# Splitting of the second column range of the first two weight tiles: low halves moved from the vector engine to the pool engine, high halves regrouped on the scalar engine

A Trainium2 kernel in raw Bass, reviewed for correctness before it was run.

## The reference

~~~python
import jax, jax.numpy as jnp
from jax import lax
import numpy as np
D_MODEL = 1024
BATCH = 1
SEQ = 512
DEPTH = 2
CHUNK = 64
LN_EPS = 1e-5
GMLP_HEADS = 4
GMLP_WIDTH = D_MODEL
GMLP_HEAD_DIM = GMLP_WIDTH // GMLP_HEADS
GMLP_BLOCK = 128
POOL_WINDOWS = (2, 4, 8, 16)
POOL_GROUPS = len(POOL_WINDOWS)
POOL_WIDTH = D_MODEL
POOL_GROUP_DIM = POOL_WIDTH // POOL_GROUPS
EVEN_IN = 3 * GMLP_WIDTH + 2 * POOL_WIDTH
EVEN_MIX = GMLP_WIDTH + POOL_WIDTH
MLA_HEADS = 16
MLA_NOPE = 128
MLA_ROPE = 64
MLA_V = 128
MLA_Q_RANK = 256
MLA_KV_RANK = 128
MLA_WIDTH = MLA_HEADS * MLA_V
ODD_IN = MLA_Q_RANK + MLA_KV_RANK + MLA_ROPE + MLA_WIDTH
ROPE_THETA = 10000.0
Q_BLOCK = 128
ATTN_SCALE = (MLA_NOPE + MLA_ROPE) ** -0.5
DEEPNORM_ALPHA = (2.0 * DEPTH) ** 0.25
DEEPNORM_BETA = (8.0 * DEPTH) ** -0.25
N_EVEN = (DEPTH + 1) // 2
N_ODD = DEPTH // 2
def layer_norm(x, g, b):
    xf = x.astype(jnp.float32)
    mu = jnp.mean(xf, axis=-1, keepdims=True)
    var = jnp.mean(jnp.square(xf - mu), axis=-1, keepdims=True)
    return ((xf - mu) * lax.rsqrt(var + LN_EPS) * g + b).astype(x.dtype)
def rms_norm(x, g):
    xf = x.astype(jnp.float32)
    ms = jnp.mean(jnp.square(xf), axis=-1, keepdims=True)
    return (xf * lax.rsqrt(ms + LN_EPS) * g).astype(x.dtype)
def rope_cos_sin(positions):
    inv = 1.0 / (ROPE_THETA ** (jnp.arange(0, MLA_ROPE, 2, dtype=jnp.float32) / MLA_ROPE))
    ang = positions.astype(jnp.float32)[..., None] * inv
    return jnp.cos(ang), jnp.sin(ang)
def apply_rope(x, cos, sin):
    half = x.shape[-1] // 2
    x1 = x[..., :half].astype(jnp.float32)
    x2 = x[..., half:].astype(jnp.float32)
    return jnp.concatenate([x1 * cos - x2 * sin, x2 * cos + x1 * sin], axis=-1).astype(x.dtype)
def gmlp_spatial_unit(u, v, norm_g, norm_b, ws, bs):
    B, S, _ = u.shape
    nb = S // GMLP_BLOCK
    v = layer_norm(v.reshape(B, S, GMLP_HEADS, GMLP_HEAD_DIM), norm_g, norm_b)
    v = v.reshape(B, nb, GMLP_BLOCK, GMLP_HEADS, GMLP_HEAD_DIM)
    pos_chunk = jnp.arange(GMLP_BLOCK) // CHUNK
    mask = pos_chunk[None, :] <= pos_chunk[:, None]
    w = jnp.where(mask[None], ws, jnp.zeros_like(ws))
    sv = jnp.einsum('hts,bnshd->bnthd', w, v) + bs.T[:, :, None]
    return u * sv.reshape(B, S, GMLP_WIDTH)
def multiscale_pool(xb, pool_w, pool_b, pool_scale):
    B, S, _ = xb.shape
    xg = xb.reshape(B, S, POOL_GROUPS, POOL_GROUP_DIM).astype(jnp.float32)
    cs = jnp.cumsum(xg, axis=1)
    t = jnp.arange(S)
    means = []
    for g, win in enumerate(POOL_WINDOWS):
        csg = cs[:, :, g]
        lagged = jnp.concatenate([jnp.zeros((B, win, POOL_GROUP_DIM), csg.dtype), csg[:, :S - win]], axis=1)
        cnt = jnp.minimum(t + 1, win).astype(jnp.float32)
        means.append((csg - lagged) / cnt[None, :, None])
    pooled = jnp.stack(means, axis=2) - xg
    y = jnp.einsum('bsgd,gde->bsge', pooled.astype(xb.dtype), pool_w).reshape(B, S, POOL_WIDTH)
    return (y + pool_b) * pool_scale
def even_mixer(h, w_in, gmlp_norm_g, gmlp_norm_b, gmlp_ws, gmlp_bs, pool_w, pool_b, pool_scale, w_out):
    proj = h @ w_in
    u, v, z_a, x_b, z_b = jnp.split(proj, [GMLP_WIDTH, 2 * GMLP_WIDTH, 3 * GMLP_WIDTH,
                                           3 * GMLP_WIDTH + POOL_WIDTH], axis=-1)
    a = gmlp_spatial_unit(u, v, gmlp_norm_g, gmlp_norm_b, gmlp_ws, gmlp_bs) * jax.nn.silu(z_a)
    b = multiscale_pool(x_b, pool_w, pool_b, pool_scale) * jax.nn.silu(z_b)
    return jnp.concatenate([a, b], axis=-1) @ w_out
def mla_mixer(h, positions, w_in, q_norm_g, kv_norm_g, w_uq, w_uk, w_uv, w_out):
    B, S, _ = h.shape
    proj = h @ w_in
    q_c, kv_c, k_r, z = jnp.split(proj, [MLA_Q_RANK, MLA_Q_RANK + MLA_KV_RANK,
                                         MLA_Q_RANK + MLA_KV_RANK + MLA_ROPE], axis=-1)
    q_c = rms_norm(q_c, q_norm_g)
    kv_c = rms_norm(kv_c, kv_norm_g)
    q = jnp.einsum('bsr,rhd->bshd', q_c, w_uq)
    q_nope, q_rope = q[..., :MLA_NOPE], q[..., MLA_NOPE:]
    cos, sin = rope_cos_sin(positions)
    q_rope = apply_rope(q_rope, cos[:, :, None, :], sin[:, :, None, :])
    k_rope = apply_rope(k_r, cos, sin)
    q_lat = jnp.einsum('bshd,rhd->bshr', q_nope, w_uk)
    nb = S // Q_BLOCK
    q_lat_b = q_lat.reshape(B, nb, Q_BLOCK, MLA_HEADS, MLA_KV_RANK).transpose(1, 0, 2, 3, 4)
    q_rope_b = q_rope.reshape(B, nb, Q_BLOCK, MLA_HEADS, MLA_ROPE).transpose(1, 0, 2, 3, 4)
    key_chunk = jnp.arange(S) // CHUNK
    def attend_block(args):
        ql, qr, i = args
        s = jnp.einsum('bqhr,bkr->bhqk', ql, kv_c) + jnp.einsum('bqhd,bkd->bhqk', qr, k_rope)
        s = s.astype(jnp.float32) * ATTN_SCALE
        q_chunk = (i * Q_BLOCK + jnp.arange(Q_BLOCK)) // CHUNK
        mask = key_chunk[None, :] <= q_chunk[:, None]
        p = jax.nn.softmax(jnp.where(mask, s, -jnp.inf), axis=-1).astype(kv_c.dtype)
        return jnp.einsum('bhqk,bkr->bqhr', p, kv_c)
    o_lat = lax.map(attend_block, (q_lat_b, q_rope_b, jnp.arange(nb)))
    o_lat = o_lat.transpose(1, 0, 2, 3, 4).reshape(B, S, MLA_HEADS, MLA_KV_RANK)
    o = jnp.einsum('bshr,rhd->bshd', o_lat, w_uv).reshape(B, S, MLA_WIDTH)
    return (o * jax.nn.silu(z)) @ w_out
def first_inputs(seed: int = 0) -> dict:
    key = jax.random.key(seed)
    ks = jax.random.split(key, 24)
    f32 = jnp.float32
    def nrm(k, shape, s):
        return s * jax.random.normal(k, shape, f32)
    x = nrm(ks[0], (BATCH, SEQ, D_MODEL), 1.0)
    c = nrm(ks[1], (BATCH, D_MODEL), 1.0)
    offs = jax.random.randint(ks[2], (BATCH, 1), 0, 4096, dtype=jnp.int32)
    positions = offs + jnp.arange(SEQ, dtype=jnp.int32)[None, :]
    ada_w = nrm(ks[3], (DEPTH, D_MODEL, 3 * D_MODEL), 0.1 * D_MODEL ** -0.5)
    ada_b = nrm(ks[4], (DEPTH, 3 * D_MODEL), 0.01)
    ln_g = 1.0 + nrm(ks[5], (DEPTH, D_MODEL), 0.02)
    ln_b = nrm(ks[6], (DEPTH, D_MODEL), 0.02)
    e_w_in = nrm(ks[7], (N_EVEN, D_MODEL, EVEN_IN), D_MODEL ** -0.5)
    gmlp_norm_g = 1.0 + nrm(ks[8], (N_EVEN, GMLP_HEAD_DIM), 0.02)
    gmlp_norm_b = nrm(ks[9], (N_EVEN, GMLP_HEAD_DIM), 0.02)
    gmlp_ws = nrm(ks[10], (N_EVEN, GMLP_HEADS, GMLP_BLOCK, GMLP_BLOCK), 0.5 * GMLP_BLOCK ** -0.5)
    gmlp_bs = 1.0 + nrm(ks[11], (N_EVEN, GMLP_HEADS, GMLP_BLOCK), 0.02)
    pool_w = nrm(ks[12], (N_EVEN, POOL_GROUPS, POOL_GROUP_DIM, POOL_GROUP_DIM), POOL_GROUP_DIM ** -0.5)
    pool_b = nrm(ks[13], (N_EVEN, POOL_WIDTH), 0.01)
    pool_scale = 1.0 + nrm(ks[14], (N_EVEN, POOL_WIDTH), 0.1)
    e_w_out = nrm(ks[15], (N_EVEN, EVEN_MIX, D_MODEL), DEEPNORM_BETA * EVEN_MIX ** -0.5)
    o_w_in = nrm(ks[16], (N_ODD, D_MODEL, ODD_IN), D_MODEL ** -0.5)
    mla_q_norm_g = 1.0 + nrm(ks[17], (N_ODD, MLA_Q_RANK), 0.02)
    mla_kv_norm_g = 1.0 + nrm(ks[18], (N_ODD, MLA_KV_RANK), 0.02)
    mla_w_uq = nrm(ks[19], (N_ODD, MLA_Q_RANK, MLA_HEADS, MLA_NOPE + MLA_ROPE), MLA_Q_RANK ** -0.5)
    mla_w_uk = nrm(ks[20], (N_ODD, MLA_KV_RANK, MLA_HEADS, MLA_NOPE), MLA_KV_RANK ** -0.5)
    mla_w_uv = nrm(ks[21], (N_ODD, MLA_KV_RANK, MLA_HEADS, MLA_V), MLA_KV_RANK ** -0.5)
    o_w_out = nrm(ks[22], (N_ODD, MLA_WIDTH, D_MODEL), DEEPNORM_BETA * MLA_WIDTH ** -0.5)
    return {"x": x, "c": c, "positions": positions, "ada_w": ada_w, "ada_b": ada_b,
            "ln_g": ln_g, "ln_b": ln_b, "e_w_in": e_w_in, "gmlp_norm_g": gmlp_norm_g,
            "gmlp_norm_b": gmlp_norm_b, "gmlp_ws": gmlp_ws, "gmlp_bs": gmlp_bs,
            "pool_w": pool_w, "pool_b": pool_b, "pool_scale": pool_scale, "e_w_out": e_w_out,
            "o_w_in": o_w_in, "mla_q_norm_g": mla_q_norm_g, "mla_kv_norm_g": mla_kv_norm_g,
            "mla_w_uq": mla_w_uq, "mla_w_uk": mla_w_uk, "mla_w_uv": mla_w_uv, "o_w_out": o_w_out}
def first_block(x, c, positions, ada_w, ada_b, ln_g, ln_b, e_w_in, gmlp_norm_g, gmlp_norm_b,
              gmlp_ws, gmlp_bs, pool_w, pool_b, pool_scale, e_w_out, o_w_in, mla_q_norm_g,
              mla_kv_norm_g, mla_w_uq, mla_w_uk, mla_w_uv, o_w_out):
    cond = jax.nn.silu(c)
    for l in range(DEPTH):
        mod = cond @ ada_w[l] + ada_b[l]
        shift, scale, gate = jnp.split(mod, 3, axis=-1)
        h = x * (1.0 + scale[:, None, :]) + shift[:, None, :]
        if l % 2 == 0:
            e = l // 2
            y = even_mixer(h, e_w_in[e], gmlp_norm_g[e], gmlp_norm_b[e], gmlp_ws[e], gmlp_bs[e],
                           pool_w[e], pool_b[e], pool_scale[e], e_w_out[e])
        else:
            o = l // 2
            y = mla_mixer(h, positions, o_w_in[o], mla_q_norm_g[o], mla_kv_norm_g[o],
                          mla_w_uq[o], mla_w_uk[o], mla_w_uv[o], o_w_out[o])
        x = layer_norm(DEEPNORM_ALPHA * x + (1.0 + gate[:, None, :]) * y, ln_g[l], ln_b[l])
    return x
D_MIX = D_MODEL
D_RET = D_MIX // 2
D_SB = D_MIX - D_RET
RET_HEADS = 4
RET_HEAD_DIM = D_RET // RET_HEADS
SB_HEADS = 8
SB_HEAD_DIM = D_SB // SB_HEADS
ROPE_BASE = 10000.0
EPS = 1e-6
ADA_SCALE = 0.2
SPLIT_SIZES = [D_RET] * 4 + [D_SB] * 4
D_IN = sum(SPLIT_SIZES)
def rms_norm_2(x, g):
    xf = x.astype(jnp.float32)
    return xf * lax.rsqrt(jnp.mean(xf * xf, axis=-1, keepdims=True) + EPS) * g.astype(jnp.float32)
def split_heads(x, n_heads):
    b, s, _ = x.shape
    return x.reshape(b, s, n_heads, -1).transpose(0, 2, 1, 3)
def merge_heads(x):
    b, h, s, d = x.shape
    return x.transpose(0, 2, 1, 3).reshape(b, s, h * d)
def rotary(x, pos):
    half = x.shape[-1] // 2
    inv = ROPE_BASE ** (-jnp.arange(half, dtype=jnp.float32) / half)
    ang = pos[:, None] * inv[None, :]
    cos, sin = jnp.cos(ang), jnp.sin(ang)
    x1, x2 = x[..., :half], x[..., half:]
    return jnp.concatenate([x1 * cos - x2 * sin, x1 * sin + x2 * cos], axis=-1)
def retention(q, k, v):
    b, h, s, d = q.shape
    n = s // CHUNK
    log_gamma = jnp.log1p(-(2.0 ** (-5.0 - jnp.arange(h, dtype=jnp.float32))))
    idx = jnp.arange(CHUNK, dtype=jnp.float32)
    dmask = jnp.exp(jnp.abs(idx[:, None] - idx[None, :])[None] * log_gamma[:, None, None])
    q_dec = jnp.exp((idx + 1.0)[None, :] * log_gamma[:, None])
    k_dec = jnp.exp((CHUNK - 1.0 - idx)[None, :] * log_gamma[:, None])
    chunk_dec = jnp.exp(CHUNK * log_gamma)
    k = k * (d ** -0.5)
    qc = q.reshape(b, h, n, CHUNK, d)
    kc = k.reshape(b, h, n, CHUNK, d)
    vc = v.reshape(b, h, n, CHUNK, v.shape[-1])
    scores = jnp.einsum('bhncd,bhnmd->bhncm', qc, kc) * dmask[None, :, None]
    o_inner = jnp.einsum('bhncm,bhnme->bhnce', scores, vc)
    kv = jnp.einsum('bhnmd,bhnme->nbhde', kc * k_dec[None, :, None, :, None], vc)
    def step(state, kv_i):
        return state * chunk_dec[None, :, None, None] + kv_i, state
    init = jnp.zeros((b, h, d, v.shape[-1]), dtype=kv.dtype)
    _, prev = lax.scan(step, init, kv)
    o_cross = jnp.einsum('bhncd,nbhde->bhnce', qc, prev) * q_dec[None, :, None, :, None]
    o = (o_inner + o_cross).reshape(b, h, s, v.shape[-1])
    mu = jnp.mean(o, axis=-1, keepdims=True)
    var = jnp.mean(jnp.square(o - mu), axis=-1, keepdims=True)
    return (o - mu) * lax.rsqrt(var + EPS)
def stick_breaking(q, k, v):
    b, h, s, d = q.shape
    nb = s // Q_BLOCK
    scale = d ** -0.5
    q_blocks = q.reshape(b, h, nb, Q_BLOCK, d).transpose(2, 0, 1, 3, 4)
    key_pos = jnp.arange(s)
    def block(args):
        qi, bi = args
        t = bi * Q_BLOCK + jnp.arange(Q_BLOCK)
        mask = key_pos[None, :] < t[:, None]
        z = jnp.einsum('bhqd,bhsd->bhqs', qi, k) * scale
        log_beta = jax.nn.log_sigmoid(z)
        log_keep = jnp.where(mask, jax.nn.log_sigmoid(-z), 0.0)
        suffix = lax.cumsum(log_keep, axis=3, reverse=True) - log_keep
        a = jnp.where(mask, jnp.exp(log_beta + suffix), 0.0)
        return jnp.einsum('bhqs,bhse->bhqe', a, v)
    out = lax.map(block, (q_blocks, jnp.arange(nb)))
    return out.transpose(1, 2, 0, 3, 4).reshape(b, h, s, v.shape[-1])
def hybrid_layer(x, c_act, norm_g, w_ada, b_ada, w_in, w_out, pos):
    mod = c_act @ w_ada + b_ada
    shift, scale, gate = jnp.split(mod, 3, axis=-1)
    h = rms_norm_2(x, norm_g) * (1.0 + scale[:, None, :]) + shift[:, None, :]
    proj = h @ w_in
    split_at = [int(i) for i in np.cumsum(SPLIT_SIZES)[:-1]]
    rq, rk, rv, rg, sq, sk, sv, sg = jnp.split(proj, split_at, axis=-1)
    y_ret = retention(rotary(split_heads(rq, RET_HEADS), pos),
                      rotary(split_heads(rk, RET_HEADS), pos),
                      split_heads(rv, RET_HEADS))
    y_ret = merge_heads(y_ret) * jax.nn.silu(rg)
    y_sb = stick_breaking(split_heads(sq, SB_HEADS), split_heads(sk, SB_HEADS),
                          split_heads(sv, SB_HEADS))
    y_sb = merge_heads(y_sb) * jax.nn.silu(sg)
    y = jnp.concatenate([y_ret, y_sb], axis=-1) @ w_out
    return x + gate[:, None, :] * y
def second_inputs(seed: int = 0) -> dict:
    key = jax.random.key(seed)
    ks = jax.random.split(key, 8)
    f32 = jnp.float32
    x = jax.random.normal(ks[0], (BATCH, SEQ, D_MODEL), f32)
    c = jax.random.normal(ks[1], (BATCH, D_MODEL), f32)
    norm_g = 1.0 + 0.02 * jax.random.normal(ks[2], (DEPTH, D_MODEL), f32)
    w_ada = jax.random.normal(ks[3], (DEPTH, D_MODEL, 3 * D_MODEL), f32) * (ADA_SCALE * D_MODEL ** -0.5)
    b_ada = 0.02 * jax.random.normal(ks[4], (DEPTH, 3 * D_MODEL), f32)
    w_in = jax.random.normal(ks[5], (DEPTH, D_MODEL, D_IN), f32) * (D_MODEL ** -0.5)
    w_out = jax.random.normal(ks[6], (DEPTH, D_MIX, D_MODEL), f32) * (D_MIX ** -0.5)
    final_g = 1.0 + 0.02 * jax.random.normal(ks[7], (D_MODEL,), f32)
    return {"x": x, "c": c, "norm_g": norm_g, "w_ada": w_ada, "b_ada": b_ada,
            "w_in": w_in, "w_out": w_out, "final_g": final_g}
def second_block(x, c, norm_g, w_ada, b_ada, w_in, w_out, final_g):
    pos = jnp.arange(x.shape[1], dtype=jnp.float32)
    c_act = jax.nn.silu(c.astype(jnp.float32))
    h = x.astype(jnp.float32)
    for layer in range(DEPTH):
        h = hybrid_layer(h, c_act, norm_g[layer], w_ada[layer], b_ada[layer],
                         w_in[layer], w_out[layer], pos)
    return rms_norm_2(h, final_g).astype(x.dtype)
def setup_inputs(seed=0):
    out = dict(first_inputs(seed))
    for name, value in second_inputs(seed + 1).items():
        if name != "x":
            out[name + "_2"] = value
    return out
def reference(
    x, c, positions, ada_w, ada_b, ln_g, ln_b, e_w_in, gmlp_norm_g, gmlp_norm_b, gmlp_ws,
    gmlp_bs, pool_w, pool_b, pool_scale, e_w_out, o_w_in, mla_q_norm_g, mla_kv_norm_g, mla_w_uq,
    mla_w_uk, mla_w_uv, o_w_out, c_2, norm_g_2, w_ada_2, b_ada_2, w_in_2, w_out_2, final_g_2,
):
    x = first_block(
        x, c, positions, ada_w, ada_b, ln_g, ln_b, e_w_in, gmlp_norm_g, gmlp_norm_b, gmlp_ws,
        gmlp_bs, pool_w, pool_b, pool_scale, e_w_out, o_w_in, mla_q_norm_g, mla_kv_norm_g,
        mla_w_uq, mla_w_uk, mla_w_uv, o_w_out,
    )
    return second_block(
        x, c_2, norm_g_2, w_ada_2, b_ada_2, w_in_2, w_out_2, final_g_2,
    )
_drawn_inputs = setup_inputs
def setup_inputs(seed=0):
    import zlib
    import numpy as np
    out = dict(_drawn_inputs(seed))
    spreads = {}
    factors = {'ada_b': 8.0,
     'gmlp_norm_g': 8.0,
     'gmlp_norm_b': 8.0,
     'gmlp_bs': 8.0,
     'pool_b': 8.0,
     'pool_scale': 4.383,
     'mla_q_norm_g': 8.0,
     'mla_kv_norm_g': 8.0,
     'norm_g_2': 8.0,
     'b_ada_2': 3.576,
     'final_g_2': 2.809}
    for name, (base, spread) in spreads.items():
        noise = np.random.default_rng([zlib.crc32(name.encode()), seed]).standard_normal(out[name].shape)
        drawn = base * np.exp(spread * noise) if base else spread * noise
        out[name] = __import__('jax').numpy.asarray(drawn.astype(out[name].dtype))
    for name, factor in factors.items():
        out[name] = (out[name] * factor).astype(out[name].dtype)
    return out
~~~

## The kernel before

This version passed the check below.

Parts that the change does not touch are left out, as marked.

~~~python
import itertools
from contextlib import ExitStack
import numpy as np
import concourse.bass as bass
from concourse import mybir
F32 = mybir.dt.float32
F32R = mybir.dt.float32r
I32 = mybir.dt.int32
ALU = mybir.AluOpType
ACT = mybir.ActivationFunctionType
AX = mybir.AxisListType
P = 128
D = 1024
S = 512
NB = S // P
DC = D // P
DEPTH = 4
HD = 256
GH = 4
WINDOWS = (2, 4, 8, 16)
PAD = 16
MH = 16
MLA_ROPE = 64
MLA_SCALE = (128 + 64) ** -0.5
ALPHA = (2.0 * 2) ** 0.25
RH = 4
SP_PAIRS = 4
TILE = 2048
HEAD_COLS = 1280
QUARTER = 512
SEC = 8
UNITS = 3 * DEPTH
FOUR_ROUNDS = 6
HALF_BLOCKS = 4
ITEMS = 2 * HALF_BLOCKS + DC - HALF_BLOCKS
MASKED = -1.0e30
INV_2PI = float(1.0 / (2.0 * np.pi))
HALF_PI = float(np.pi / 2)
PI_DOWN = 3.1415925
ROUND = 1.5 * 2.0 ** 23
TWO_PI_PARTS = (6.28125, 0.0019350051879882812, 3.0199159795e-07)
COL = {}
# ... lines 43 to 48 left out
NCOL = _n
MAT = {}
# ... lines 51 to 54 left out
NMAT = _m
DIRECT_PIECES = {(0, 0): (1, 3, 5, 7), (0, 1): (1, 3, 5, 7), (1, 0): (1, 3, 5, 7), (1, 1): ()}
FIRST_BLOCKS = 5
X_PARTS = ((0, 2), (2, 4), (4, 5), (5, 8))
X_PART_OF = {k: i for i, (a, b) in enumerate(X_PARTS) for k in range(a, b)}
GROUPS = ((0,), (1,), (2, 3, 4, 5), (6, 7, 8, 9), (10, 11))
GROUP_OF = {u: g for g, units in enumerate(GROUPS) for u in units}
REDUX_BEHIND = {17: GROUPS[2]}
PIECES_WITH = {}
# ... lines 64 to 68 left out
def plan_steps():
# ... lines 70 to 75 left out
    def begin(late_ada=False, late_low=False, split=True):
        T = st["T"]
# ... lines 78 to 80 left out
    def chunk(kind, T, tmp=True, post=True, cast=False, val=False, **kw):
        C = st["C"]
# ... lines 83 to 197 left out
    T = begin(split=False)
# ... lines 199 to 203 left out
    T = begin(split=False)
# ... lines 205 to 207 left out
    for kind in ("U", "Z", "ZB"):
        for i in range(4):
            T = begin()
# ... lines 211 to 219 left out
    for g in range(4):
        T = begin()
# ... lines 222 to 224 left out
        if g == 3:
            T = begin(late_ada=True)
# ... lines 227 to 233 left out
    for n in range(DC):
        if n > 0:
            T = begin()
# ... lines 237 to 239 left out
    T = begin()
# ... lines 241 to 244 left out
    T = T + 1
    steps.append(dict(op="qkv_squares"))
    after_tile(T)
    for i in range(8):
        T = begin()
# ... lines 250 to 277 left out
    for n in range(DC):
        T = begin()
# ... lines 280 to 282 left out
    for l in (2, 3):
        base = 8 * (l - 2)
        norm = None
        for u in range(8):
            a = u - 1
            T = begin()
# ... lines 289 to 310 left out
            T = begin(late_ada=u == SP_PAIRS, late_low=u == SP_PAIRS) if u > 0 else second
# ... lines 312 to 327 left out
        C = st["C"] + (l == 2)
# ... lines 329 to 331 left out
        T = begin(late_ada=True, late_low=True)
# ... lines 333 to 348 left out
        for i in range(4):
            if i > 0:
                T = begin()
# ... lines 352 to 355 left out
def build(nc, wt, adat, colst, matst, rmatst, xt, pos, wst, bst, poolt, decayt, rot, out):
    steps, totals, tile_done, tmp_owner, redux_chunk, head_tile, spare_tiles = plan_steps()
    NT = totals["T"]
# ... lines 359 to 366 left out
    with ExitStack() as ctx:
        def sem(name):
            return ctx.enter_context(nc.semaphore(name))
# ... lines 370 to 433 left out
        KB = 1024
# ... lines 435 to 515 left out
        bank = ctx.enter_context(nc.psum_tensor("bank", [P, 8, S], F32))
# ... lines 517 to 645 left out
        Z_TILES = [((0, 3, 0),), ((0, 2, 0), (0, 0, 384)), ((0, 1, 0), (1, 1, 256)), ((1, 2, 0), (1, 0, 384)),
                   ((1, 3, 0),)]
        Z_BANKS = [[4, 5, 6, 2, 3]] + [[4, 5, 6, 7, 2]] * (SP_PAIRS - 1)
        Z_AT = {(e, i): (t, c0) for t, tile in enumerate(Z_TILES) for e, i, c0 in tile}
        A_TILES = [((0, 0, 0),), ((0, 1, 0), (0, 3, 384)), ((0, 2, 0), (1, 2, 256)), ((1, 1, 0), (1, 3, 384)),
                   ((1, 0, 0),)]
        SCORE_PLACE = [(1, 0), (1, P), (2, 0), (3, 0)]
        TURN_PLACE = [(4, 0), (4, P), (0, 0), (4, 0)]
        RET_PLACE = [(0, 0), (1, 0), (2, 0), (1, 384)]
# ... lines 655 to 684 left out
        FIRST_COLS = (slice(0, FIRST_BLOCKS * P), slice(FIRST_BLOCKS * P, D))
        FIRST_WEIGHTS = (slice(0, FIRST_BLOCKS * HD), slice(FIRST_BLOCKS * HD, TILE))
        FIRST_K = (range(FIRST_BLOCKS), range(FIRST_BLOCKS, DC))
        FIRST_ORDER = [(part, u, k) for part in range(2) for u in range(2) for k in range(SEC)
# ... lines 689 to 724 left out
        LEFT, RIGHT, ALL = slice(0, S // 2), slice(S // 2, S), slice(0, S)
        HALVES = (LEFT, RIGHT)
        def columns(d):
            return slice(0, NB) if d["half"] is None else slice(2 * d["half"], 2 * d["half"] + 2)
        BLOCK = [(k, tok) for tok in HALVES for k in range(HALF_BLOCKS)] + [(k, ALL) for k in range(HALF_BLOCKS, DC)]
        MIX_ORDER = [4, 5, 6, 7, 0, 1, 2, 3]
        av_parts = av_both[:].rearrange("p b e (x r) -> p b (e x) r", r=64)
        av_high, av_low = av_parts[:, :, 0:4:3, :], av_parts[:, :, 1:3, :]
        H_T_BASE = {1: 0, 2: ITEMS, 3: 2 * ITEMS}
        RET_UNIT = [8 * (r // RH) + SP_PAIRS + r % RH for r in range(2 * RH)]
        HEAD_CHUNK = tile_done[head_tile - 1][1]
        stats = [d for d in steps if d["op"] == "stat_cols"]
        RET_INDEX = {d["stat"]: i for i, d in enumerate(d for d in stats if d["lhs"] == "ret2")}
        RET_STAT = {i: s for s, i in RET_INDEX.items()}
        LEFT_STAT = {(d["border"], d["lhs"]): d["stat"] for d in stats if d["half"] == 0}
        H_BASE = {0: 0, 1: DC, 2: DC + ITEMS, 3: DC + 2 * ITEMS}
        X_NEW = {1: 0, 2: DC}
# ... lines 742 to 744 left out
        Y_CHUNK = {d["g"]: d["C"] for d in kinds if d["kind"] == "Y" and d["e"] == 1}
        AG_CHUNK = {d["g"]: d["C"] for d in kinds if d["kind"] == "AG"}
        PAIRED = [d for d in kinds if d["kind"] == "V" and d["h"] < 2 and d["c"] == 0]
        IN_PAIRS = {d["C"] + c for d in PAIRED for c in range(2)}
        FOURS = {d["C"]: kinds[i:i + 4] for i, d in enumerate(kinds) if (d["kind"], d.get("n", d.get("u"))) in
                 (("QC", 0), ("AQ", 0))}
        IN_FOURS = {C + i for C in FOURS for i in range(4)}
        BORDER_FOUR = dict(zip((1, 2, 3), FOURS.values()))
# ... lines 753 to 755 left out
        FIRST_TURN = {d["l"]: d for d in kinds if d["kind"] == "VT" and d["u"] == 0}
        OUT3_SECOND = next(d for d in kinds if d["kind"] == "OUT3" and d["n"] == 2)
        OUT3_EARLY = 4
        ENTRY_REDUX = next(d["C"] for d in kinds if d["kind"] == "redux" and d["units"] == GROUPS[3])
        QC_CHUNK = min(d["C"] for d in kinds if d["kind"] == "QC")
        XB_LAST = max(d["C"] for d in kinds if d["kind"] == "XB")
        SPLIT_POST = {d["C"]: d["post"] for d in kinds if d["kind"] in ("AQ", "AK", "VT") and d["u"] < SP_PAIRS}
        LAST_IN_HALVES = [d for d in kinds if d.get("halves")]
        HALF_COUNT = {d["C"]: i + 1 for i, d in enumerate(LAST_IN_HALVES)}
# ... lines 765 to 796 left out
        POST_VT_BEFORE = {}
# ... lines 798 to 808 left out
        def _(sp):
            sp.dma_start(cols[:], colst).then_inc(cols_in, 16)
            def weights(T, part):
                c = FIRST_WEIGHTS[part]
                sp.dma_start(w_raw[T][:, c], wt[T, :, c]).then_inc((w_landed if part else first_landed)[T], 16)
            def ada_pair(i, part):
                c = FIRST_COLS[part]
# ... lines 816 to 839 left out
            def load(T):
                if before_in[T] >= 0:
                    sp.wait_ge(w_lo_done, before_in[T] + 1)
                if 2 <= before_in[T] - head_tile <= MH // 2:
                    sp.wait_ge(uv_lo_done, before_in[T] - head_tile - 1)
# ... lines 845 to 851 left out
                n = cols_of[T]
                sp.dma_start(w_raw[wb[T]][:, 0:n], wt[T, :, 0:n]).then_inc(w_landed[wb[T]], 16)
            def pieces(T):
                for q in PIECES_WITH.get(T, ()):
# ... lines 856 to 890 left out
        def _(pe):
# ... lines 892 to 904 left out
            def chunk_pair(d, ks):
                T, C = d["T"], d["C"]
# ... lines 907 to 917 left out
            def fours(l, items):
# ... lines 919 to 923 left out
                if 0 in items:
                    pe.wait_ge(w_lo_done, four[-1]["T"] + 1)
                def product(d, k, tok, start, stop):
                    T, a = d["T"], k * HD + d["sub"] * P
# ... lines 928 to 1022 left out
            def out_part(d):
                T, C = d["T"], d["C"]
                for i in d["part"]:
                    k = MIX_ORDER[i]
                    if i == 0:
                        pe.wait_ge(w_lo_done, T + 1)
                        for c in range(2):
                            wait_taken(pe, BEFORE_IN_BANK[C + c])
# ... lines 1031 to 1037 left out
            def chunk(d, late=False, early=False):
# ... lines 1039 to 1044 left out
                if C == PAIRED[0]["C"]:
                    for pair in PAIRED:
                        pe.wait_ge(w_lo_done, pair["T"] + 1)
                        chunk_pair(pair, FIRST_K[1])
                if C in IN_PAIRS or kind in ("OUT2", "OUT3") and d["n"] < 2:
# ... lines 1050 to 1134 left out
            def first_sums(part, u, bk):
# ... lines 1136 to 1140 left out
                ins.then_inc(first_full, 1)
            def first_blocks():
                pe.wait_ge(first_lo, 1)
                chunk_pair(PAIRED[0], FIRST_K[0])
# ... lines 1145 to 1154 left out
            def head_qr(j):
                T = head_tile + j
                pe.wait_ge(w_lo_done, T + 1)
                if j == 0:
                    pe.wait_ge(qk_lo, 4)
# ... lines 1160 to 1168 left out
            def head_q(t):
                j, e = t // 2, t % 2
                T = head_tile + j
# ... lines 1172 to 1184 left out
            def head_v(j, half):
                T = head_tile + j
# ... lines 1187 to 1256 left out
            for d in steps:
                op = d["op"]
                if op == "tile":
                    if d["T"] >= 2:
                        pe.wait_ge(w_lo_done, d["T"] + 1)
                elif op == "chunk":
                    chunk(d)
# ... lines 1264 to 1270 left out
                elif op == "first_mods":
                    first_mods()
                elif op == "first_blocks":
                    first_blocks()
                elif op == "gain_sums":
                    pe.wait_ge(gain_part_done, 1)
# ... lines 1277 to 1295 left out
                elif op == "out_part":
                    if d["l"] == 3 and d["part"] == (DC - 1,):
                        pe.wait_ge(w_lo_done, OUT3_SECOND["T"] + 1)
                        chunk(OUT3_SECOND, early=True)
                    out_part(d)
# ... lines 1301 to 1345 left out
                elif op == "head":
# ... lines 1347 to 1371 left out
                    if before:
                        head_turn(t - 1, NB - 1)
                        if t == MH:
                            pe.wait_ge(w_lo_done, OUT1_FIRST["T"] + 1)
                            pe.wait_ge(exp_done, NB * MH)
                            pe.wait_ge(t_taken, NB * MH - 1)
# ... lines 1378 to 1438 left out
        def _(act):
            link = chain(act, "act")
            def split_tile(T):
# ... lines 1442 to 1448 left out
                else:
                    wait_tile_done(act, before_in[T])
                act.activation(w_hi[wb[T]][:, 0:n], w_raw[wb[T]][:, 0:n], ACT.Copy).then_inc(w_hi_done, 1)
            def split_first(T, part, signal):
                c = FIRST_WEIGHTS[part]
                act.wait_ge((w_landed if part else first_landed)[T], 16)
                act.activation(w_hi[T][:, c], w_raw[T][:, c], ACT.Copy).then_inc(signal, 1)
            def split_late(T, c):
                act.wait_ge(v_full, 2 * (T - head_tile - 1))
                act.activation(w_hi[wb[T]][:, c], w_raw[wb[T]][:, c], ACT.Copy).then_inc(uv_hi_done, 1)
            def high(l, j):
                k, tok = BLOCK[j]
# ... lines 1461 to 1562 left out
                    dst = v_raw[:]
                elif kind == "AG":
                    g = d["g"]
                    if g >= 2:
                        act.wait_ge(mixf_done, g - 1)
                    func, dst = ACT.Silu, ag[:, g % 2, :]
                act.activation(dst, src, func, scale=scale, bias=bias).then_inc(chunk_taken, 1)
            act.wait_ge(cols_in, 16)
            act.activation(cond[:], col("c", 0, 16), ACT.Silu).then_inc(cond_done, 1)
            split_first(0, 0, first_hi)
            act.wait_ge(rmats_in, 16)
            act.activation(rmats[:, 0:3, :].rearrange("p a b -> p (a b)"), rmats_raw[:, 0:3 * P],
                           ACT.Copy).then_inc(masks_done, 1)
            v_count = 0
            for d in steps:
                op = d["op"]
                if op == "tile":
                    for T in split_with(d["T"]) if d["split"] else ():
                        split_tile(T)
                elif op == "split_ahead":
                    split_tile(d["T"])
                elif op == "first_blocks":
                    split_first(1, 0, first_hi)
                    split_first(0, 1, w_hi_done)
                elif op == "chunk":
                    chunk(d)
                    if d["kind"] == "V":
                        v_count += 1
                        act.wait_ge(v_var_done, v_count)
                        act.activation(v_sd[:], v_mv[:, :, 1], ACT.Sqrt, bias=col("eps", 0)).then_inc(v_sd_done, 1)
                elif op == "stat_cols":
                    c = columns(d)
                    act.wait_ge(stv_done, d["stat"] + 1)
                    act.activation(st_sd[:, c], st_var[:, c], ACT.Sqrt,
                                   bias=eps_ln[:] if d["mean"] else eps_rho[:] if d["lhs"] == "derived" else
                                   col("eps", d["eps"])).then_inc(sts_done, 1)
                elif op == "h" and d["l"] == 0:
                    for k in FIRST_K[d["part"]]:
                        act.wait_ge(first_cols, d["part"] + 1)
                        act.wait_ge(x_landed[X_PART_OF[k]], 16)
                        act.activation(h_hi[:, k, :], x[:, k, :], ACT.Identity, scale=h_scale[:, 0, k:k + 1],
                                       bias=h_shift[:, 0, k:k + 1]).then_inc(h_hi_done, 1)
                    if d["part"] == 1:
                        split_first(1, 1, w_hi_done)
                elif op == "out_add":
                    l, half = d["l"], d["half"]
                    tok = HALVES[half]
                    act.wait_ge(sums_done, l + 1)
                    for c in d["last"]:
                        if half == 0:
                            act.wait_ge(left_done, HALF_COUNT[c["C"]])
                        else:
                            act.wait_ge(post_done, c["post"])
                        dst = sqr if c["n"] == DC - 1 else sum1
                        act.activation(dst[:, tok], x[:, c["n"], tok], ACT.Square).then_inc(last_sq, 1)
                elif op == "blocks":
                    blocks(d["l"], d["part"])
                elif op == "mixb_split" and "T" in d:
                    for n in d["part"]:
                        act.wait_ge(post_done, post_of["Y", 0, n, 0])
                        act.activation(mixb_hi[:, n, :], park[:, n, :], ACT.Copy).then_inc(mixb_hi_done, 1)
                elif op == "trig":
                    act.wait_ge(ang_done, 1)
                    act.activation(sin1[:], ang[:, 1, :], ACT.Sin, scale=col("inv", 1)).then_inc(trig_done, 1)
                    act.wait_ge(ang_done, 2)
                    act.activation(cos1[:], ang[:, 2, :], ACT.Sin).then_inc(trig_done, 1)
                elif op == "head_entry":
                    act.wait_ge(qr_full, 1)
# ... lines 1631 to 1640 left out
                elif op == "head":
# ... lines 1642 to 1673 left out
                    T = splits_in(t)
# ... lines 1675 to 1757 left out
        def _(dve):
            link = chain(dve, "dve")
            def split_tile(T):
                n = early_columns(T)
                dve.wait_ge(w_hi_done, T + 1)
                dve.tensor_tensor(w_lo[wb[T]][:, 0:n], w_raw[wb[T]][:, 0:n], f(w_hi[wb[T]][:, 0:n]),
                                  ALU.subtract).then_inc(w_lo_done, 1)
            def split_late(T, c):
                dve.wait_ge(uv_hi_done, T - head_tile - 1)
                dve.tensor_tensor(w_lo[wb[T]][:, c], w_raw[wb[T]][:, c], f(w_hi[wb[T]][:, c]),
                                  ALU.subtract).then_inc(uv_lo_done, 1)
            def split_first(T, part, ready, signal):
                c = FIRST_WEIGHTS[part]
                dve.wait_ge(ready, T + 1)
                dve.tensor_tensor(w_lo[T][:, c], w_raw[T][:, c], f(w_hi[T][:, c]), ALU.subtract).then_inc(signal, 1)
            def first_piece(i):
                part, u, k = FIRST_ORDER[i]
# ... lines 1775 to 1827 left out
            def chunk(d):
# ... lines 1829 to 1848 left out
                elif kind == "V":
# ... lines 1850 to 1861 left out
                    for i in range(2):
                        ins = dve.tensor_scalar(vn[:, h % 2, 2 * c + i, :], t[:, i * HD:(i + 1) * HD],
                                                v_mv[:, i, 0:1], v_rs[:, i:i + 1], ALU.subtract, ALU.mult)
                elif kind == "U":
                    dve.wait_ge(sv_taken, n + 1)
                    ins = dve.tensor_tensor(park[:, n, :], park[:, n, :], t, ALU.mult)
                elif kind == "Z":
                    dve.wait_ge(post_done, post_of["U", 0, n, 0])
                    dve.tensor_tensor(park[:, n, :], park[:, n, :], t, ALU.mult).then_inc(val_done, 1)
                    dve.wait_ge(cast_done, d["cast"] + 1)
                    ins = dve.tensor_tensor(mixa_lo[:, n, :], park[:, n, :], f(mixa_hi[:, n, :]), ALU.subtract)
                elif kind == "XB":
                    g = d["g"]
# ... lines 1875 to 1888 left out
                    ins = dve.scalar_tensor_tensor(pooled[:, g % 2, n % 2, :], cur[:, PAD:], 1.0 / win,
                                                   src[:, PAD:], ALU.mult, ALU.subtract)
                elif kind == "Y":
                    ins = dve.scalar_tensor_tensor(park[:, n, :], t, col("pool_scale", n), park[:, n, :],
# ... lines 1893 to 1908 left out
                elif kind == "VT" and d["u"] < SP_PAIRS:
                    ins = dve.tensor_tensor(av_low, bank[:, CHUNK_BANK[C], :].rearrange("p (b e r) -> p b e r", b=NB, e=2),
                                            f(av_high), ALU.subtract)
                elif kind in ("AQ", "AK") and d["u"] < SP_PAIRS:
                    for e in range(2):
                        own, other = slice(64 * e, 64 * e + 64), slice(64 - 64 * e, P - 64 * e)
                        if kind == "AK":
                            ins = dve.tensor_tensor(k_both[other, e, :], bank[own, CHUNK_BANK[C], :], f(k_both[own, e, :]),
                                                    ALU.subtract)
                        else:
                            ins = dve.scalar_tensor_tensor(q_low[own, e, :], bank[own, CHUNK_BANK[C], :], 0.125,
                                                           f(q_dup[own, e, :]), ALU.mult, ALU.subtract)
                elif kind in ("AQ", "AK"):
                    if d["u"] == SP_PAIRS:
# ... lines 1923 to 1927 left out
                elif kind == "VT":
                    dve.wait_ge(cast_done, d["cast"] + 1)
                    ins = dve.tensor_tensor(av_lo[:].rearrange("p b r -> p (b r)"), t,
                                            f(av_hi[:].rearrange("p b r -> p (b r)")), ALU.subtract)
                ins.then_inc(post_done, 1)
            def out_add(d):
# ... lines 1934 to 1947 left out
            def low(l, j):
# ... lines 1949 to 1951 left out
                dve.tensor_tensor(h_lo[:, k, tok], tmp[:, 2 + j % 2, tok], f(h_hi[:, k, tok]),
                                  ALU.subtract).then_inc(h_lo_done, 1)
            def plain(l, j, si):
                k, tok = BLOCK[j]
# ... lines 1956 to 1960 left out
                dve.tensor_tensor(x[:, k, tok], x[:, k, tok], bank[:, 5, tok],
                                  ALU.subtract).then_inc(h_t if l == 1 else ln_t, 1)
            def scaled(l, j, si):
                k, tok = BLOCK[j]
# ... lines 1965 to 2026 left out
            def h_low(k):
                dve.wait_ge(h_hi_done, k + 1)
                dve.wait_ge(h_v_done, k + 1)
                dve.tensor_tensor(h_lo[:, k, :], tmp[:, 2 + k % 2, :], f(h_hi[:, k, :]),
                                  ALU.subtract).then_inc(h_lo_done, 1)
            def h_columns(l):
                shift, scale = mod[:, 24 * l:24 * l + 8], mod[:, 24 * l + 8:24 * l + 16]
# ... lines 2034 to 2050 left out
            def statistics(d):
# ... lines 2052 to 2063 left out
                if d["mean"]:
                    link(dve.tensor_scalar(mean, held(1), w, None, ALU.mult))
                    link(dve.tensor_tensor(sq, mean, mean, ALU.mult))
                    link(dve.scalar_tensor_tensor(var, held(0), w, sq, ALU.mult, ALU.max))
                    dve.tensor_tensor(var, var, sq, ALU.subtract).then_inc(stv_done, 1)
                    if d["border"] == 2:
                        dve.scalar_tensor_tensor(p, mean, gain_sum[:, 1:2], held(3), ALU.mult, ALU.add)
                        link(dve.scalar_tensor_tensor(u, mean, gain_sum[:, 0:1], held(2), ALU.mult, ALU.subtract))
                        link(dve.tensor_tensor(u, u, mean, ALU.mult))
                        link(dve.scalar_tensor_tensor(q, u, 2.0, held(4), ALU.mult, ALU.add))
# ... lines 2074 to 2085 left out
            def angles():
# ... lines 2087 to 2091 left out
                for dst, turn, more in ((a1, 0.0, 0.0), (a2, 0.25, HALF_PI)):
                    link(dve.tensor_scalar(rope_t[:], a0, INV_2PI, turn, ALU.mult, ALU.add))
                    link(dve.tensor_scalar(rope_t[:], rope_t[:], ROUND, None, ALU.add))
                    link(dve.tensor_scalar(rope_t[:], rope_t[:], ROUND, None, ALU.subtract))
                    link(dve.scalar_tensor_tensor(dst, rope_t[:], -TWO_PI_PARTS[0], a0, ALU.mult, ALU.add))
                    link(dve.scalar_tensor_tensor(dst, rope_t[:], -TWO_PI_PARTS[1], dst, ALU.mult, ALU.add))
# ... lines 2098 to 2114 left out
            def rope_low(j, e):
                r, other = slice(64 * e, 64 * e + 64), slice(64 - 64 * e, P - 64 * e)
                dve.wait_ge(qr_hi_done, 2 * j + e + 1)
                rot = q_rot[j % 2][e]
                dve.tensor_tensor(rot[other, :], rope_y[r, :], f(rot[r, :]), ALU.subtract).then_inc(qr_lo_done, 1)
            def head(t):
                here, ahead = 0 <= t < MH, t + 1 < MH
                T = splits_in(t)
                odd = (t + 1) // 2 if here and ahead and t % 2 == 1 else None
                def low_query():
                    dve.wait_ge(qn_hi_done, t + 2)
                    dve.tensor_tensor(qn_lo[:], bank[:, 7, :], f(qn_hi[:]), ALU.subtract).then_inc(qn_lo_done, 1)
                if 0 <= t - 2 < MH:
                    dve.wait_ge(pv_full, t - 1)
# ... lines 2129 to 2150 left out
                if ahead and here:
                    dve.wait_ge(ql_hi_done, t + 2)
                    dve.tensor_tensor(ql_lo[:], bank[:, 7, :], f(ql_hi[:]), ALU.subtract).then_inc(ql_lo_done, 1)
                if odd:
                    rope_low(odd, 1)
# ... lines 2156 to 2172 left out
            for src, dst, w in ((cond[:], cond_four, 4), (cond[:, 8:16], cond_pair, 2)):
                n = P // w
                for e in range(w):
                    for i in range(w):
                        dve.tensor_copy(dst[n * e:n * e + n, :, i], src[n * i:n * i + n, :]).then_inc(cond_spread, 1)
            split_first(0, 0, first_hi, first_lo)
            left, right = first_summed(0, 1), first_summed(1, 0)
            for i in range(left):
                first_piece(i)
            for d in steps:
                op = d["op"]
                if op == "tile":
                    T = d["T"]
# ... lines 2186 to 2217 left out
                        dve.scalar_tensor_tensor(park[:, n, :].rearrange("p (b t) -> p b t", b=NB),
                                                 bank[:, 4 + j, :].rearrange("p (b t) -> p b t", b=NB),
                                                 col("gmlp_g", j),
                                                 rb[:, n:n + 1, :].broadcast_to([P, NB, P]),
                                                 ALU.mult, ALU.add).then_inc(sv_taken, 1)
                elif op == "mixb_split":
                    for n in d["part"]:
                        dve.wait_ge(mixb_hi_done, n + 1)
                        dve.tensor_tensor(mixb_lo[:, n, :], park[:, n, :], f(mixb_hi[:, n, :]),
                                          ALU.subtract).then_inc(mixb_lo_done, 1)
                    if "T" in d:
                        ada_pieces(d["T"])
                elif op == "split_ahead":
                    split_tile(d["T"])
                elif op == "h" and d["part"] == 0:
                    first_columns(0)
                    for k in FIRST_K[0]:
                        h_low(k)
                        if 1 <= k < FIRST_BLOCKS:
                            first_piece(left + k - 1)
                elif op == "first_blocks":
                    split_first(1, 0, first_hi, first_lo)
                    for i in range(left + FIRST_BLOCKS - 1, right):
                        first_piece(i)
                    split_first(0, 1, w_hi_done, w_lo_done)
                    for i in range(right, len(FIRST_ORDER)):
                        first_piece(i)
                    first_columns(1)
                elif op == "h" and d["part"] == 1:
                    for k in FIRST_K[1]:
                        h_low(k)
                    split_first(1, 1, w_hi_done, w_lo_done)
                    dve.wait_ge(layer0_in, 32)
                    dve.memset(ws[64:P, :, 0:64], 0.0).then_inc(ws_done, 1)
                    dve.tensor_reduce(quarter[:], ident.rearrange("p (e r) -> p e r", e=4), AX.X,
                                      ALU.add).then_inc(quarter_done, 1)
                elif op == "out_add":
                    out_add(d)
                elif op == "border_cols":
                    if d["l"] < DEPTH:
                        h_columns(d["l"])
                elif op == "blocks":
                    blocks(d)
                elif op == "gain_sums":
                    g, b = col("ln_g", DC, DC), col("ln_b", DC, DC)
                    link(dve.tensor_tensor(gain_sq[:], b, b, ALU.mult))
                    link(dve.tensor_reduce(gain_part[:, 2:3], gain_sq[:], AX.X, ALU.add))
                    dve.tensor_tensor(gain_sq[:], g, g, ALU.mult)
                    link(dve.tensor_tensor(gain_bias[:], g, b, ALU.mult))
                    dve.tensor_copy(gain_cols[:, 0:1], ones[:, 0:1])
                    dve.tensor_copy(gain_cols[:, 1:2], gain_sq[:, DC - 1:DC])
                    dve.tensor_copy(gain_cols[:, 2:3], gain_bias[:, DC - 1:DC])
                    dve.tensor_reduce(gain_part[:, 0:1], gain_sq[:], AX.X, ALU.add)
                    dve.tensor_reduce(gain_part[:, 1:2], gain_bias[:], AX.X, ALU.add).then_inc(gain_part_done, 1)
                    dve.wait_ge(gain_full, 1)
                    dve.tensor_scalar(gain_sum[:, 0:1], bank[:, 7, 0:1], 0.5, None, ALU.mult)
# ... lines 2274 to 2289 left out
                elif op == "q_norm":
# ... lines 2291 to 2294 left out
                    for c in range(2):
                        dve.wait_ge(qk_hi, c + 1)
                        dve.tensor_tensor(qc_lo[:, c, :], qkv[:, c, :], f(qc_hi[:, c, :]),
                                          ALU.subtract).then_inc(qk_lo, 1)
                elif op == "kv_norm":
                    dve.wait_ge(stb_done, d["s"] + 1)
# ... lines 2301 to 2303 left out
                    dve.wait_ge(qk_hi, 3)
                    dve.tensor_tensor(kv_lo[:], kv_f[:], f(kv_hi[:]), ALU.subtract).then_inc(qk_lo, 1)
                elif op == "k_rope":
                    rope(qkv[:, 3, :], cos1[:], sin1[:], rope_t[:], rope_y[:], 32, qk_val)
                    dve.wait_ge(qk_hi, 4)
                    dve.tensor_tensor(kr_lo[:], rope_y[:], f(kr_hi[:]), ALU.subtract).then_inc(qk_lo, 1)
                elif op == "head_entry":
                    dve.wait_ge(qr_taken, 1)
                    rope(qr_f[:], cos1[:], sin1[:], rope_t[:], rope_y[:], 32, qr_val)
                    dve.wait_ge(qn_hi_done, 1)
                    dve.tensor_tensor(qn_lo[:], bank[:, 7, :], f(qn_hi[:]), ALU.subtract).then_inc(qn_lo_done, 1)
                    rope_low(0, 0)
                    rope_low(0, 1)
                    dve.wait_ge(ql_hi_done, 1)
                    dve.tensor_tensor(ql_lo[:], bank[:, 7, :], f(ql_hi[:]), ALU.subtract).then_inc(ql_lo_done, 1)
                elif op == "head":
                    head(d["h"])
# ... lines 2321 to 2347 left out
                elif op == "att_scores":
# ... lines 2349 to 2360 left out
                    for i in range(3):
                        n = (S, S, 2 * P)[i]
                        dve.wait_ge(rs_hi_done, 3 * r + i + 1)
                        dve.tensor_tensor(sp_lo[:, i, 0:n], sp_f[:, i, 0:n], f(sp_hi[:, i, 0:n]),
                                          ALU.subtract).then_inc(rs_lo_done, 1)
                elif op == "att_mid" and d["u"] < SP_PAIRS:
                    s = SP_PAIRS * (d["l"] - 2) + d["u"]
                    dve.wait_ge(turned_full, 5 * (s + 1))
                    for i in range(5):
                        dve.wait_ge(a_hi_done, 5 * s + i + 1)
                        dve.tensor_tensor(sp_lo[:, i, :], bank[:, 2 + i, :], f(sp_hi[:, i, :]),
                                          ALU.subtract).then_inc(a_lo_done, 1)
                elif op == "att_out" and d["u"] < SP_PAIRS:
                    s = SP_PAIRS * (d["l"] - 2) + d["u"]
# ... lines 2375 to 2390 left out
                elif op == "mix_split":
                    l = d["l"]
                    for i in d["low"]:
                        k = MIX_ORDER[i]
                        dve.wait_ge(m_hi_done, DC * (l - 2) + i + 1)
                        dve.tensor_tensor(h_lo[:, k, :], mixf[:, k, :], f(h_hi[:, k, :]),
                                          ALU.subtract).then_inc(m_lo_done, 1)
                elif op == "late_low":
                    for t in split_with(d["T"]):
# ... lines 2400 to 2406 left out
        def _(pool):
# ... lines 2408 to 2429 left out
            for d in steps:
# ... lines 2431 to 2448 left out
                            pool.wait_ge(chunk_taken, taken(C + 1))
                        t = tmp[:, d["m"] % 4, :]
                        if kind == "Z":
                            ins = cast(mixa_hi[:, d["n"], :], park[:, d["n"], :])
                        elif kind in ("AQ", "AK"):
                            wait_unit_scores(pool, d["g"] - 1)
                            ins = cast(ak_hi if kind == "AK" else aq_hi, rot_y[:])
                        elif kind == "VT":
                            wait_unit_out(pool, d["g"] - 1)
                            ins = cast(av_hi[:].rearrange("p b r -> p (b r)"), t)
                        ins.then_inc(cast_done, 1)
                    if kind[:3] == "OUT" and not d.get("halves"):
                        pool.wait_ge(post_done, d["post"])
                        sums(d["n"], l < 2)
                elif op == "att_out" and d["u"] < SP_PAIRS:
                    pool.wait_ge(ao_sum, 2 * (SP_PAIRS * (d["l"] - 2) + d["u"] + 1))
                    pool.wait_ge(chunk_taken, taken(AG_CHUNK[d["g"]] + 1))
                    pool.tensor_tensor(mixf[:, RH + d["u"], :], o_sum[:], ag[:, d["g"] % 2, :],
                                       ALU.mult).then_inc(mixf_done, 1)
                elif op == "mixb_split":
                    pool.wait_ge(chunk_full, XB_LAST + 1)
                    for n in () if "T" in d else d["part"]:
                        pool.wait_ge(post_done, post_of["Y", 0, n, 0])
                        cast(mixb_hi[:, n, :], park[:, n, :]).then_inc(mixb_hi_done, 1)
                elif op == "h" and d["l"] == 0:
                    for k in FIRST_K[d["part"]]:
                        pool.wait_ge(first_cols, d["part"] + 1)
                        pool.wait_ge(x_landed[X_PART_OF[k]], 16)
                        if k >= 2:
                            pool.wait_ge(h_lo_done, k - 1)
                        pool.tensor_scalar(tmp[:, 2 + k % 2, :], x[:, k, :], h_scale[:, 0, k:k + 1],
                                           h_shift[:, 0, k:k + 1], ALU.mult, ALU.add).then_inc(h_v_done, 1)
                elif op == "blocks":
                    l = d["l"]
                    if d["part"] == 0:
                        pool.wait_ge(cols_done, l)
                    for j in (range(0, 3), range(3, HALF_BLOCKS), range(HALF_BLOCKS, ITEMS))[d["part"]]:
                        k, tok = BLOCK[j]
                        t = x[:, k, tok] if l == 1 else tmp[:, j % 2, tok]
                        pool.wait_ge(h_t, H_T_BASE[l] + j + 1)
                        if j >= 2:
                            pool.wait_ge(h_lo_done, H_BASE[l] + j - 1)
                        pool.tensor_scalar(tmp[:, 2 + j % 2, tok], t, h_scale[:, l, k:k + 1],
                                           h_shift[:, l, k:k + 1], ALU.mult, ALU.add).then_inc(h_v_done, 1)
                elif op == "q_norm":
                    for c in range(2):
                        pool.wait_ge(qk_val, c + 1)
                        cast(qc_hi[:, c, :], qkv[:, c, :]).then_inc(qk_hi, 1)
                elif op == "kv_norm":
# ... lines 2498 to 2502 left out
                elif op == "head":
                    t = d["h"]
                    if 0 <= t - 2 < MH:
# ... lines 2506 to 2508 left out
                        pool.tensor_tensor(mixc_lo[:, t - 2, :], sz[:, t - 2, :], f(mixc_hi[:, t - 2, :]),
                                           ALU.subtract).then_inc(mc_lo_done, 1)
                    if rope_pair_at(t) is not None:
                        j = rope_pair_at(t)
# ... lines 2513 to 2520 left out
def kernel(x, c, positions, ada_w, ada_b, ln_g, ln_b, e_w_in, gmlp_norm_g, gmlp_norm_b, gmlp_ws, gmlp_bs,
# ... lines 2522 to 2525 left out
    A = np.asarray
# ... lines 2527 to 2574 left out
    sign = np.tile(np.repeat(np.array([1.0, -1.0], f32), 32), 2)
    colst = np.concatenate([
        col(ada_b), col(b_ada_2), col(c), col(c_2), col(ln_g), col(ln_b), col(gmlp_norm_g), col(gmlp_norm_b),
        col(pool_b), col(pool_scale), col(mla_q_norm_g), col(mla_kv_norm_g), col(norm_g_2), col(final_g_2),
        np.tile(inv1, 4)[:, None], sign[:, None], np.full((P, 1), 1e-5, f32), np.full((P, 1), 1e-6, f32),
# ... lines 2580 to 2612 left out
    args = [nc.dram_tensor(k, v.shape, mybir.dt.from_np(v.dtype), kind="ExternalInput").ap()
            for k, v in arrays.items()]
    out = nc.dram_tensor("out", (P, DC, S), F32, kind="ExternalOutput").ap()
# ... lines 2616 to 2619 left out
~~~

## The change

The start of the kernel is bound by the vector engine, which reduces the first modulation pieces and also forms the low halves of weight tiles 0 and 1. The change moves the low halves of columns 1280 to 2047 to the pool engine, which forms them in the `first_blocks` step as soon as each high half is ready. The scalar engine now makes both of these high halves back to back before the second part of `h`. The `w_hi_done` and `w_lo_done` counts stay the same, so later waits keep their values.

~~~diff
--- before.py
+++ after.py
@@ -1583,8 +1583,9 @@
                     split_tile(d["T"])
                 elif op == "first_blocks":
                     split_first(1, 0, first_hi)
                     split_first(0, 1, w_hi_done)
+                    split_first(1, 1, w_hi_done)
                 elif op == "chunk":
                     chunk(d)
                     if d["kind"] == "V":
                         v_count += 1
@@ -1601,10 +1602,8 @@
                         act.wait_ge(first_cols, d["part"] + 1)
                         act.wait_ge(x_landed[X_PART_OF[k]], 16)
                         act.activation(h_hi[:, k, :], x[:, k, :], ACT.Identity, scale=h_scale[:, 0, k:k + 1],
                                        bias=h_shift[:, 0, k:k + 1]).then_inc(h_hi_done, 1)
-                    if d["part"] == 1:
-                        split_first(1, 1, w_hi_done)
                 elif op == "out_add":
                     l, half = d["l"], d["half"]
                     tok = HALVES[half]
                     act.wait_ge(sums_done, l + 1)
@@ -2238,16 +2237,14 @@
                 elif op == "first_blocks":
                     split_first(1, 0, first_hi, first_lo)
                     for i in range(left + FIRST_BLOCKS - 1, right):
                         first_piece(i)
-                    split_first(0, 1, w_hi_done, w_lo_done)
                     for i in range(right, len(FIRST_ORDER)):
                         first_piece(i)
                     first_columns(1)
                 elif op == "h" and d["part"] == 1:
                     for k in FIRST_K[1]:
                         h_low(k)
-                    split_first(1, 1, w_hi_done, w_lo_done)
                     dve.wait_ge(layer0_in, 32)
                     dve.memset(ws[64:P, :, 0:64], 0.0).then_inc(ws_done, 1)
                     dve.tensor_reduce(quarter[:], ident.rearrange("p (e r) -> p e r", e=4), AX.X,
                                       ALU.add).then_inc(quarter_done, 1)
@@ -2469,8 +2466,14 @@
                     pool.wait_ge(chunk_full, XB_LAST + 1)
                     for n in () if "T" in d else d["part"]:
                         pool.wait_ge(post_done, post_of["Y", 0, n, 0])
                         cast(mixb_hi[:, n, :], park[:, n, :]).then_inc(mixb_hi_done, 1)
+                elif op == "first_blocks":
+                    for T in range(2):
+                        c = FIRST_WEIGHTS[1]
+                        pool.wait_ge(w_hi_done, T + 1)
+                        pool.tensor_tensor(w_lo[T][:, c], w_raw[T][:, c], f(w_hi[T][:, c]),
+                                           ALU.subtract).then_inc(w_lo_done, 1)
                 elif op == "h" and d["l"] == 0:
                     for k in FIRST_K[d["part"]]:
                         pool.wait_ge(first_cols, d["part"] + 1)
                         pool.wait_ge(x_landed[X_PART_OF[k]], 16)
~~~

## The check

The check is the build for the chip, then a run in the instruction-level simulator with its race detector on. The run must end, and the outputs must be finite and agree with the reference within bounds. The ways it can end:

A. it passes
B. a data race: two accesses to the same memory (SBUF, PSUM or DRAM) that nothing orders, a PSUM bank conflict among them
C. a semaphore race: a wait that different increments can meet, or an increment or clear that is not ordered with a wait and can change what the wait sees
D. deadlock or hang: instructions wait on each other for ever, whether the build finds the cycle, the simulator stops, or the run times out
E. NaN or inf turns up in an output or on the way
F. wrong values: finite, but they differ from the reference by more than the check allows
G. a read of memory that was never written or still holds another tile's data, or an access out of bounds
H. the build refuses the kernel: no space, an operand or instruction that the hardware rules do not allow, or a check of the builder such as low-precision accumulation
I. the chip stops the program with an error

## The review, before the run

**Order of steps.** DVE runs `h` part 0, then `first_blocks` (ending in `first_columns(1)`), then `h` part 1. Pool and ACT walk the same list. The new pool branch therefore falls between its two `h` parts.

**Counts.** ACT still raises `w_hi_done` to 1 for tile 0 and to 2 for tile 1. Pool waits for 1 and 2 and raises `w_lo_done` to 1 and 2. DVE supplies the increments from 3 on. The totals are unchanged.

**Two engines on `w_lo_done`.** DVE must not reach its first `split_tile` before pool's two increments. In `h` part 1, `h_low(k)` waits for `h_v_done >= k + 1` with k = 5..7. Pool raises those after its `first_blocks` work, in order. In the old version ACT made the increment for tile 1 in `h` part 1, so no later tile can be split before that step. This is safe.

**Deadlock.** Pool needs ACT, and ACT needs `w_landed[0]` and `w_landed[1]`. The visible part of the DVE piece chain does not wait for pool's new work. No cycle is visible.

**PE reads.** PE waits for `w_lo_done` `pair["T"] + 1` before `chunk_pair(pair, FIRST_K[1])`. The old count of 1 also came before `h_low(5)`, so `chunk_pair` must already have its own wait for `h_lo`. The first column range is guarded by `first_lo`.

**Operands.** Pool already does the same F32R subtraction for `mixc_lo`. The column ranges are disjoint and the values are identical. `w_raw` is ordered for pool through ACT's DMA wait and `w_hi_done`. The next writer of `w_hi` goes through `wait_tile_done`, and the next writer of `w_lo` follows it through `w_hi_done`.

**Reuse of `w_raw`: the doubtful place.** `load(T)` overwrites a raw buffer after `sp.wait_ge(w_lo_done, before_in[T] + 1)`. Formerly all low splits of the weight tiles came from DVE. `w_lo_done >= 2` then also proved that `split_first(1, 0, first_hi, first_lo)` had finished reading `w_raw[1][:, 0:1280]`. Now pool gives that count.

- **Tile 0.** Pool's `h` part 0 waits for `first_cols >= 1`. DVE posts that after `split_first(0, 0, ...)`, so tile 0 is covered.
- **Tile 1.** DVE runs `split_first(1, 0, ...)` at the start of `first_blocks`, after `h_low(4)`. Pool's last visible wait on DVE is `h_lo_done >= k - 1` at k = 4, which is 3, so it only proves `h_low(2)`. Its new waits concern ACT alone. ACT's `split_first(1, 0, first_hi)` needs the landed DMA and does not wait for the DVE split. Pool can therefore raise `w_lo_done` to 2 with the DVE read still outstanding.

The SP load with `before_in[T] == 1` writes the whole raw buffer, including columns 0 to 1279. Nothing visible orders it after that DVE read, and `load` shows no wait for `first_lo >= 2`. The late-column case has its own `uv_lo_done` wait for just this purpose.

A hidden SP wait on modulation slots could close the gap, but only if it reaches pieces processed after the split. DVE handles the four pieces of part 1, unit 0 that are not direct during `h` part 0, before the split, so a wait on those would not help. Any reuse of first-piece staging that relied on `w_lo_done >= 2` has lost its ordering in the same way.

In time the DVE read probably ends well before the refill, so the values would likely be right. A detector that follows ordering rather than timing would still report it. The least trust goes to the reload of `w_raw[1]`.

Chances: A 39%, B 48%, C 5%, D 4%, E 0.5%, F 1%, G 1%, H 1%, I 0.5%.

Forecast: B

## The result

The version failed with a data race.

~~~text
RaceCondition: Single-core race (core 0)
WRITE(w_raw1_88) without proper synchronization with prior op READ(w_raw1_88) which is DVE instruction #42, but this WRITE is only synchronized with DVE instructions through #36. The current op is SDMA packets on HWDGE queue of SP (qSPDynamicHW) engines 0,1,2,3,4,5,6,7,8,9,10,11,12,13,14,15 (#30 on engine 0).
Prior Instruction I-10370 : DVE TensorTensor wait:S[first_hi]>=2 out=[dt.float32r@w_lo1_92_set:[[2048, 128], [1, 1280]]] in=[dt.float32@w_raw1_88_set:[[2048, 128], [1, 1280]], dt.float32@w_hi1_90_set:[[2048, 128], [1, 1280]]] op=AluOpType.subtract  update:S[first_lo]++1
Current Instruction I-225 :  SP DMACopy wait:S[w_lo_done]>=2 out=[dt.float32@w_raw1_88_set:[[2048, 128], [1, 2048]]] in=[dt.float32@wt_set+786432:[[2048, 128], [1, 2048]]] queue=qSPDynamicHW mode=Copy oob_is_err=True cce_op=AluOpType.bypass single_packet=False ant_dge_precooked=True  update:S[w_landed1]+=16
~~~

## The repair

A later version passed the same check. Against the failing version:

~~~diff
--- before.py
+++ after.py
@@ -834,18 +834,20 @@
             features(3)
             for i in range(SEC // 2, SEC):
                 ada_pair(i, 1)
             weights(1, 1)
             sp.dma_start(ws[:], wst).then_inc(layer0_in, 16)
             sp.dma_start(bs[:], bst).then_inc(layer0_in, 16)
             def load(T):
                 if before_in[T] >= 0:
                     sp.wait_ge(w_lo_done, before_in[T] + 1)
+                if before_in[T] in range(2):
+                    sp.wait_ge(first_lo, before_in[T] + 1)
                 if 2 <= before_in[T] - head_tile <= MH // 2:
                     sp.wait_ge(uv_lo_done, before_in[T] - head_tile - 1)
                 if T == spare_tiles[0]:
                     sp.wait_ge(mixb_lo_done, DC)
                     sp.wait_ge(chunk_full, Y_CHUNK[3] + 1)
                 elif T == spare_tiles[1]:
                     sp.wait_ge(pv_full, MH)
                 elif T == spare_tiles[2]:
                     sp.wait_ge(ro_full, RH)
~~~

## Why

The fault is a lost implication. No count went wrong.

`load(T)` refills a raw weight buffer after `sp.wait_ge(w_lo_done, before_in[T] + 1)`. For the tile that reuses the buffer of tile 1, this is the message's `wait:S[w_lo_done]>=2`. The source offset 786432 is 3 × 128 × 2048, so the refill is tile 3 if `wt` holds 128 × 2048 elements per tile.

Four reads of `w_raw[1]` must end before that refill. ACT and the low split each read the two column ranges 0:1280 and 1280:2048.

Before the change, DVE made both low splits. It ran `split_first(1, 0, first_hi, first_lo)` in `first_blocks` and `split_first(1, 1, w_hi_done, w_lo_done)` later, in `h` part 1. The second one raised `w_lo_done` to 2. One wait on the last DVE split thus covered the earlier DVE read as well, although that read signals only `first_lo`.

The change gives the increment to pool: `pool.tensor_tensor(w_lo[T][:, c], w_raw[T][:, c], f(w_hi[T][:, c]),` with `.then_inc(w_lo_done, 1)`. The value 2 is still reached, but it now speaks for pool's own read. It speaks for ACT's two reads as well, through ACT's order and `w_hi_done`. For DVE it speaks only as far as pool, or ACT before it raised `w_hi_done`, has waited on DVE. The waits shown for ACT up to there reach no further than `first_cols` at 1.

In `h` part 0, with k up to 4, pool's last such wait is `pool.wait_ge(h_lo_done, k - 1)`, which is 3. That proves `h_low(2)`. In `first_blocks` pool waits only on `w_hi_done`, which ACT raises.

The tool's numbers fit this. Between `h_low(2)` and `split_first(1, 0, ...)`, DVE issues the first piece of k = 2, `h_low(3)`, its piece, `h_low(4)` and its piece. That is five instructions if each `first_piece` issues one. `h_low(2)` is then #36 and the split is #42, which are exactly the two numbers in the message. The body of `first_piece` is left out, so the count rests on that assumption. The read itself is certain: `wait:S[first_hi]>=2`, output `w_lo1` with 1280 columns, update of `first_lo`.

The repair adds two lines to `load`: `if before_in[T] in range(2):` and `sp.wait_ge(first_lo, before_in[T] + 1)`. In the code shown, `first_lo` is raised only by the two DVE splits of the first column range, tile 0 first and tile 1 second. For `before_in[T] == 1` the DMA now waits for 2, the completion of the very read in the message. This is a cure: it orders the refill behind the read. The older wait on `w_lo_done` stays and is still needed for pool's range.

For `before_in[T] == 0` the new wait asks for 1. By the code shown it appears redundant. Pool waited for `first_cols` at 1 or more before its `first_blocks` work, and DVE comes to `first_columns(0)` after `split_first(0, 0, ...)`. Pool's wait for `h_lo_done` at 3 proves the same, since `h_low(2)` also follows that split on DVE. The step order itself is left out of the listing. The repaired version passed with both cases covered. No run of a version that waits only for tile 1 is shown.

The report lists the DVE read as the prior op and the refill as the current one, and it does not say that any value changed. It names the missing order only.

## On a chip

Yes, in principle. If the DMA lands before DVE has read columns 0 to 1279, `w_lo[1]` becomes the new tile's raw values minus the old tile's high half, and the products go wrong with finite values. The Trainium Architecture page says the engines run in parallel and calls unsynchronised access to the same memory a real hazard; whether DVE would ever lag that far behind pool is not shown.

## The review in hindsight

The review named the fault and the letter. The deciding step was to ask what `w_lo_done >= 2` had proved before the change besides its own increment: "`w_lo_done >= 2` then also proved that `split_first(1, 0, first_hi, first_lo)` had finished reading". It then followed pool's waits on DVE back to "it only proves `h_low(2)`", which fits the message's "through #36" if each `first_piece` is one instruction.

Two side remarks stayed unproved. The sentence that the pieces handled in `h` part 0 are "the four pieces of part 1, unit 0 that are not direct" was stated as fact, although `first_summed` and part of `FIRST_ORDER` are left out. The remark about first-piece staging was conditional, and the runs do not settle it: the repaired version passed without a line of its own for it, but the new wait stands on SP and so also holds back SP's later DMAs until that DVE split is done.

## What to carry to other kernels

When a signalling instruction moves to another engine, equal counts are not enough. For each wait on that semaphore, list every access that the old signal covered through the old engine's program order and its waits and that conflicts with the work behind the wait, and check that each of them is still ordered before that work, through the new signal or otherwise, for example by a wait of the waiter itself. Take special care where a buffer is consumed in column ranges with different semaphores and refilled whole: check that the refill is ordered behind every reader of every range.
